# A change to a kernel

A Trainium2 kernel in raw Bass. Each change is traced through the code before it is run; then its result is given, and at the end why.

## The inputs

From the reference program:

~~~python
D_MODEL = 2048
BATCH = 1
SEQ = 512
DEPTH = 1
DEC_BATCH = 8
DEC_SEQ = 8
PAST_LEN = 2048
PAGE_SIZE = 128
ATT_WIDTH = D_MODEL // 2
SSM_WIDTH = D_MODEL - ATT_WIDTH
HEAD_DIM = 128
N_ATT_HEADS = ATT_WIDTH // HEAD_DIM
SSM_GROUP = 16
N_SSM_GROUPS = SSM_WIDTH // SSM_GROUP
SSM_STATE = 64
D_FF = 4 * D_MODEL
Q_BLOCK = 128
ALPHA = (2 * DEPTH) ** 0.25
BETA = (8 * DEPTH) ** -0.25
LN_EPS = 1e-5
N_MOD = 6
IN_COLS = 3 * ATT_WIDTH + N_ATT_HEADS + SSM_WIDTH
SCALE = HEAD_DIM ** -0.5
FORGET_BIAS_LO = 2.0
FORGET_BIAS_HI = 10.0
kernel_name = "fox_s5_parallel_heads_deepnorm_adaln_step"
~~~

The reference program's inputs, by name, type and shape:

~~~text
x_prompt: float32 [1, 512, 2048]
x_sample: float32 [8, 8, 2048]
c_prompt: float32 [1, 2048]
c_sample: float32 [8, 2048]
cache_k: float32 [1, 160, 128, 8, 128]
cache_v: float32 [1, 160, 128, 8, 128]
cache_logf: float32 [1, 160, 128, 8]
state_ssm_re: float32 [1, 8, 64, 64]
state_ssm_im: float32 [1, 8, 64, 64]
page_table: int32 [8, 16]
w_ada: float32 [1, 2048, 12288]
b_ada: float32 [1, 12288]
w_in: float32 [1, 2048, 4104]
b_f: float32 [1, 8]
w_o: float32 [1, 2048, 2048]
a_re: float32 [1, 64, 64]
a_im: float32 [1, 64, 64]
log_dt: float32 [1, 64]
b_re: float32 [1, 64, 64, 16]
b_im: float32 [1, 64, 64, 16]
c_re: float32 [1, 64, 16, 64]
c_im: float32 [1, 64, 16, 64]
d_skip: float32 [1, 64, 16]
w_glu: float32 [1, 64, 16, 32]
b_glu: float32 [1, 64, 32]
ln1_g: float32 [1, 2048]
ln1_b: float32 [1, 2048]
w_up: float32 [1, 2048, 8192]
w_down: float32 [1, 8192, 2048]
ln2_g: float32 [1, 2048]
ln2_b: float32 [1, 2048]
~~~

## The kernel

This version passes the check below. Parts that the changes do not touch are left out, as marked.

~~~python
import math
from contextlib import ExitStack
import concourse.bass as bass
from concourse import mybir
ALU = mybir.AluOpType
ACT = mybir.ActivationFunctionType
AX = mybir.AxisListType
F32 = mybir.dt.float32
F32R = mybir.dt.float32r
I32 = mybir.dt.int32
P = 128
D = 2048
KC = D // P
SEQ = 512
NB = 8
NQ = 8
NS = NB * NQ
NT = SEQ // P
TILES = NT + 1
# ... lines 20 to 28 left out
T = 8
NCH = SEQ // T
NJ = NCH + NB
# ... lines 32 to 45 left out
NR = 3
NW = 3
GK = 2
CW = 512
# ... lines 50 to 57 left out
def bank(t, c):
    if t < 3:
        return (2 if c % 2 == 0 or c < 8 else 5) + t
    return t - 3
def program(nc, a, o):
    with ExitStack() as ctx:
        base = 16512
        end = 229368
        def at(name, shape, off, dt=F32):
            n = 4
            for s in shape[1:]:
                n *= s
            assert base + off + n <= end, (name, base + off + n, end)
            return nc.alloc_sbuf_tensor_at(name, shape, dt, offset=base + off)
# ... lines 72 to 86 left out
        def B(name):
            return REUSED[name][1] if name in REUSED else 0
        def S(name):
            if name in REUSED:
                name = REUSED[name][0]
            if name not in sems:
                sems[name] = ctx.enter_context(nc.semaphore(name))
            return sems[name]
# ... lines 95 to 102 left out
        W0 = 20224
        ident = const("ident", [P, P])
# ... lines 105 to 115 left out
        mv = const("mv", [P, 2])
# ... lines 117 to 121 left out
        soft = const("soft", [P, 8])
# ... lines 123 to 126 left out
        SL = GK * CW * 4
# ... lines 128 to 132 left out
        xhi = at("xhi", [P, KC, SEQ], X0, F32R)
        xlo = at("xlo", [P, KC, SEQ], X0 + 32768, F32R)
        xsm = at("xsm", [P, KC, 2 * NS], X0 + 65536, F32R)
        R0 = X0 + 73728
        ps = [ctx.enter_context(nc.psum_tensor(f"ps{i}", [P, 512], F32)) for i in range(8)]
# ... lines 138 to 141 left out
        gate_d = scratch("gate_d", (2, P + NS, D))
# ... lines 143 to 154 left out
        csum = [at(f"csum{i}", [64, CW], R0 + 49152 + 2048 * i) for i in range(2)]
# ... lines 156 to 169 left out
        PJ = [("k", AW, 0), ("k", AW + CW, 1), ("q", 0, 0), ("q", CW, 1),
              ("v", 2 * AW, 0), ("v", 2 * AW + CW, 1), ("u", 3 * AW + H, 0), ("u", 3 * AW + H + CW, 1)]
        NGC = KC // GK
        def tile_rows(t):
            return P if t < NT else NS
        def split_act(e, g, gl, first, hid):
            e.wait_ge(S(f"raw_full{gl % NR}"), 16 * (g // NR) + 16)
            if not first:
                e.wait_ge(S("w_used"), g - NW + 1)
            nc.scalar.activation(whi[gl % NW][:, :, :], raw[gl % NR][:, :, :], ACT.Copy).then_inc(S("w_hi"), 1)
        def split_dve(e, g, gl):
            e.wait_ge(S("w_hi"), g + 1)
            nc.vector.tensor_tensor(wlo[gl % NW][:, :, :], raw[gl % NR][:, :, :],
                                    whi[gl % NW][:, :, :].bitcast(F32), ALU.subtract).then_inc(S("w_lo"), 1)
        def load_w(e, g, gl, src, first):
            if not first:
                e.wait_ge(S("w_lo"), g - NR + 1)
            e.dma_start(raw[gl % NR][:, :, :], src.rearrange("(k p) n -> p k n", p=P)).then_inc(
                S(f"raw_full{gl % NR}"), 16)
        def pe_chunk(e, c, g0, gl0, kinds, nk, hi, lo, sm, free, after=None, need=None):
            for gi in range(nk // GK):
                e.wait_ge(S("w_lo"), g0 + gi + 1)
                hw, lw = whi[(gl0 + gi) % NW], wlo[(gl0 + gi) % NW]
                for k2 in range(GK):
                    k = gi * GK + k2
                    for t in range(TILES):
                        if need is not None and t in (0, NT):
                            need(k, t)
                        if k == 0 and free is not None:
                            free(e, t)
                        acc = ps[bank(t, c)]
                        st, en = k == 0, k == nk - 1
                        if t < NT and kinds == "w":
                            n = slice(t * P, t * P + P)
                            nc.tensor.matmul(acc[:, :], hw[:, k2, n], hi[:, k, :], start=st, stop=False)
                            nc.tensor.matmul(acc[:, :], hw[:, k2, n], lo[:, k, :], start=False, stop=False)
                            mm = nc.tensor.matmul(acc[:, :], lw[:, k2, n], hi[:, k, :], start=False, stop=en)
                        elif t < NT:
                            n = slice(t * P, t * P + P)
                            nc.tensor.matmul(acc[:, :], hi[:, k, n], hw[:, k2, :], start=st, stop=False)
                            nc.tensor.matmul(acc[:, :], lo[:, k, n], hw[:, k2, :], start=False, stop=False)
                            mm = nc.tensor.matmul(acc[:, :], hi[:, k, n], lw[:, k2, :], start=False, stop=en)
                        else:
                            nc.tensor.matmul(acc[:, :], sm[:, k, :], hw[:, k2, :], start=st, stop=False)
                            mm = nc.tensor.matmul(acc[:, :], sm[:, k, :], lw[:, k2, :], start=False, stop=en)
                            if k2 == GK - 1:
                                mm.then_inc(S("w_used"), 1)
                        if en and t < NT:
                            mm.then_inc(S(f"acc{t}"), 1)
                if after is not None:
                    after(g0 + gi)
        def norm_dve(e, own, name, src, t, wait, rnd=0, dst=None, st=None):
# ... lines 222 to 232 left out
            nc.vector.tensor_scalar(rstd[0:r, 0:1], mv[0:r, 1:2], EPS, None, ALU.add).then_inc(S(name + "_var"), 1)
# ... lines 234 to 243 left out
        GROUPS = [(t, q) for t in range(NT) for q in range(4)] + [(NT, 0), (NT, 1)]
        def turn_pe(e, name, src, t, rnd=0):
            e.wait_ge(S(name + "_xn"), TILES * rnd + t + 1)
# ... lines 247 to 260 left out
        def turn_dve(e, own, name, t, shift, rnd=0):
# ... lines 262 to 290 left out
        def turn_src(i, rnd):
            t, _ = GROUPS[i]
            return (val2 if rnd else val)[i % 2][:, :].rearrange("p (k n) -> p k n", k=4 if t < NT else 8)
        def turn_act(e, name, i, rnd=0):
            e.wait_ge(S(name + "_val"), NGR * rnd + i + 1)
            nc.scalar.activation(turn_dst(i, 0), turn_src(i, rnd), ACT.Copy).then_inc(S(name + "_hi"), 1)
        def turn_pool(e, name, i, rnd=0):
            e.wait_ge(S(name + "_hi"), NGR * rnd + i + 1)
            nc.gpsimd.tensor_tensor(turn_dst(i, 1), turn_src(i, rnd), turn_dst(i, 0).bitcast(F32),
                                    ALU.subtract).then_inc(S(name + "_lo"), 1)
# ... lines 301 to 324 left out
        def gate_dma(e, ev):
# ... lines 326 to 334 left out
            e.dma_start(gate_d[i // 4, rows, cols], gstage[0:NS if sm else P, int(sm), :]).then_inc(S("gate_out"), 16)
            if sm and i < 7:
                bias_in(e, i + 1)
        def bias_in(e, i):
# ... lines 339 to 341 left out
            e.dma_start(badaw[:, :], a["b_ada"][0:1, col:col + CW]).then_inc(S("badaw_in"), 16)
# ... lines 343 to 411 left out
        def p_sp(e):
# ... lines 413 to 415 left out
            e.wait_ge(S("w_used"), NGT)
            for i, src in enumerate([qs_d, o["k_sample"][0].rearrange("b q h d -> (b q) (h d)"), us_d]):
                e.dma_start(tok[:, i, :], src).then_inc(S("tok_in"), 16)
# ... lines 419 to 425 left out
        def p_pool(e):
            own = owns["pool"]
            e.wait_ge(S("w_used"), NGT)
            nc.gpsimd.tensor_copy(hsel[:, :, :], ident[0:H, 0:H].unsqueeze(2).to_broadcast([H, H, P])).then_inc(
# ... lines 430 to 433 left out
            nc.gpsimd.tensor_copy(bgr[:, :, :, :], bgi[:, :, :].unsqueeze(2).to_broadcast([G, 2, T, GC])).then_inc(
# ... lines 435 to 450 left out
        def p_pe(e):
# ... lines 452 to 455 left out
            e.wait_ge(S("csum"), len(PJ))
# ... lines 457 to 474 left out
            nc.tensor.transpose(ps[5][0:NS, NT * H:NT * H + H], logf[:, SEQ:], ident[0:H, 0:H]).then_inc(S("lfT"), 1)
# ... lines 476 to 565 left out
        def p_act(e):
            for n in range(2 * NT):
# ... lines 568 to 571 left out
                nc.scalar.activation(kout[t % 2][:, hh * 512:hh * 512 + 512], ps[6 + n % 2][:, :], ACT.Copy).then_inc(
# ... lines 573 to 583 left out
            for h in range(H):
# ... lines 585 to 588 left out
                for i in range(NT):
                    n = 4 * h + i
                    e.wait_ge(S("p_t"), n + 1)
                    nc.scalar.activation(pT[h % 2][:, 0:i + 1, i * P:i * P + P],
                                         ps[4 + i % 2][:, 0:(i + 1) * P].rearrange("p (k n) -> p k n", n=P),
                                         ACT.Copy).then_inc(S("p_T"), 1)
                e.wait_ge(S("p_acc"), h + 1)
                nc.scalar.activation(qT[:, h, :], ps[6 + h % 2][:, :], ACT.Copy).then_inc(S("p_o"), 1)
# ... lines 597 to 710 left out
        def s_pe(e):
# ... lines 712 to 764 left out
            for b in range(16):
# ... lines 766 to 768 left out
                for q in range(4):
                    g = 4 * b + q
                    gp, r = g // 2, g % 2
                    acc = ps[2 + b % 4][:, q * NJ:q * NJ + NJ]
# ... lines 773 to 797 left out
        def s_pool(e):
# ... lines 799 to 806 left out
            for k in range(2):
# ... lines 808 to 813 left out
                nc.gpsimd.tensor_tensor(Y[1][:, gs, :, :], Y[1][:, gs, :, :], ytmp[1][:, :, :, :],
                                        ALU.subtract).then_inc(S("Y_im"), 1)
# ... lines 816 to 824 left out
            for g in range(G):
                if g >= 2:
                    e.wait_ge(S("bd_used"), g - 1)
                nc.gpsimd.tensor_tensor(
                    bd[g % 2][:, :, :, :],
                    wrep[:, g, :].rearrange("p (h e) -> p h e", h=2).unsqueeze(2).to_broadcast([P, 2, T, GC]),
                    m8[:, :].unsqueeze(1).unsqueeze(3).to_broadcast([P, 2, T, GC]), ALU.mult).then_inc(S("bd"), 1)
# ... lines 832 to 860 left out
        V = nc.vector
# ... lines 862 to 1058 left out
        def s_act(e):
            p_done(e)
            for b in range(NX):
# ... lines 1062 to 1064 left out
                nc.scalar.activation(XT[b % 2][:, :, :], ps[6 + b % 2][:, :].rearrange("p (q n) -> p q n", q=4),
                                     ACT.Copy).then_inc(S("X_T"), 1)
            e.wait_ge(S("hs"), 1)
            e.wait_ge(S("Hz0"), 1)
            for r in range(2):
                rp = slice(r * 64, r * 64 + 64)
                nc.scalar.activation(Hz[rp, :, 1, r, 0:NCH], Hst[rp, 0:NCH, 1, :].rearrange("p j g -> p g j"),
                                     ACT.Copy).then_inc(S("Hz"), 1)
# ... lines 1073 to 1080 left out
        RING = 12
# ... lines 1082 to 1090 left out
        one = at("one", [P, PAGE], W0 + 73728)
# ... lines 1092 to 1119 left out
        def cache_pages(e, ns):
            loads = page_list()
            e.wait_ge(S("pages_in"), 16)
            for n in ns:
                cache, b, k, _ = loads[n]
# ... lines 1125 to 1127 left out
                if k < PAGES:
                    c = b * PAGES + k
                    r = e.value_load(pages[0:1, c:c + 1], min_val=0, max_val=NPOOL - 1)
                    dst, src = pg[n % RING][:, :], a[cache][0][bass.ds(r, 1)].rearrange("o p h d -> (o p) (h d)")
                else:
                    dst, src = pg[n % RING][0:NQ, :], o["v_sample"][0, b].rearrange("q h d -> q (h d)")
                e.dma_start(dst, src).then_inc(S(f"page{n % RING}"), 16)
# ... lines 1135 to 1138 left out
        def d_pool(e):
# ... lines 1140 to 1161 left out
            e.wait_ge(S("D"), B("D") + 1)
            e.dma_start(d_d[:, :, :], pre[:, :, :]).then_inc(S("D_out"), 16)
            e.wait_ge(S("D_out"), B("D_out") + 16)
            for b in range(NB):
# ... lines 1166 to 1173 left out
                nc.gpsimd.tensor_tensor(dlo[:, :], draw[:, :], dhi[:, :].bitcast(F32), ALU.subtract).then_inc(
                    S("d_lo"), 1)
        def d_pe(e):
# ... lines 1177 to 1184 left out
            def turn(i, pages_):
                for x in pages_:
                    e.wait_ge(S(f"page{x % RING}"), B(f"page{x % RING}") + 16 * (x // RING) + 16)
                for h in range(H):
# ... lines 1189 to 1191 left out
                    for k, x in enumerate(pages_):
                        mm = nc.tensor.transpose(ps[KTB[h % 4]][:, k * P:k * P + P], pg[x % RING][:, h * DH:h * DH + DH],
                                                 ident[:, :])
                    mm.then_inc(S("kturn_d"), 1)
            def score(i):
# ... lines 1197 to 1203 left out
                for half in range(2):
                    acc = ps[3 + half]
                    nc.tensor.matmul(acc[:, :], sel[:, half, :], dhi[:, cols], start=True, stop=False)
                    nc.tensor.matmul(acc[:, :], sel[:, half, :], dlo[:, cols], start=False, stop=True)
                    for j in range(4):
                        h = 4 * half + j
                        mm = nc.tensor.matmul(acc[32 * j:32 * j + NQ, :], qTs[:, h, b * NQ:b * NQ + NQ],
                                              KT[i % 2][:, h, :], start=False, stop=True, skip_group_check=True)
                mm.then_inc(S("s_done"), 1)
                if i % KG == KG - 1:
                    if b:
                        e.wait_ge(S("n_ev"), B("n_ev") + b)
                    for half in range(2):
                        acc = ps[2][:, 256 + 8 * half:264 + 8 * half]
                        cols = slice(b * NQ, b * NQ + NQ)
                        nc.tensor.matmul(acc, sel[:, half, :].bitcast(F32), nfc[:, SEQ + b * NQ:SEQ + b * NQ + NQ],
                                         start=True, stop=True, skip_group_check=True)
                        for j in range(4):
                            h = 4 * half + j
                            mm = nc.tensor.matmul(acc[32 * j:32 * j + NQ, :], qTs[:, h, cols], kTs[:, h, cols],
                                                  start=False, stop=True, skip_group_check=True)
                    mm.then_inc(S("n_acc"), 1)
            def values(b, xs):
# ... lines 1227 to 1233 left out
                def turn_p(k):
# ... lines 1235 to 1238 left out
                    for half in range(2):
                        c = half * P
                        mm = nc.tensor.transpose(ps[PTB[m % 2]][0:rows, c:c + P], sc[b % 2][:, half, k * P:k * P + rows],
                                                 ident[:, :])
# ... lines 1243 to 1260 left out
                for half in range(2):
                    mm = nc.tensor.transpose(ps[7][:, half * P:half * P + P], outO[:, half, :], ident[:, :])
# ... lines 1263 to 1275 left out
            e.wait_ge(S("D"), B("D") + 1)
# ... lines 1277 to 1283 left out
        def kt_evac(e, i, odd):
            if i >= 2:
                e.wait_ge(S("s_done"), B("s_done") + i - 1)
            for h in range(odd, H, 2):
# ... lines 1288 to 1290 left out
                else:
                    nc.scalar.activation(KT[i % 2][:, h, :], ps[KTB[h % 4]][:, :], ACT.Copy).then_inc(S("kt_a"), 1)
        def d_act(e):
# ... lines 1294 to 1297 left out
            for i in range(NG):
# ... lines 1299 to 1304 left out
                for half in range(2):
                    nc.scalar.activation(sc[b % 2][:, half, i % KG * 512:i % KG * 512 + 512],
                                         ps[3 + half][:, :], ACT.Copy).then_inc(S("s_cp"), 1)
# ... lines 1308 to 1316 left out
        def d_dve(e):
# ... lines 1318 to 1330 left out
            V.tensor_tensor(pre[:, :, :], offs[:, :].unsqueeze(2).to_broadcast([P, H, PAGE]), pre[:, :, :],
                            ALU.subtract).then_inc(S("D"), 1)
# ... lines 1333 to 1352 left out
            for i in range(NG):
# ... lines 1354 to 1361 left out
                if i % KG == KG - 1:
# ... lines 1363 to 1365 left out
                    V.tensor_tensor(sc[b % 2][:, :, PAST:PAST + NQ],
                                    ps[2][:, 256:272].rearrange("p (a t) -> p a t", a=2),
                                    cm8[:, :].unsqueeze(1).to_broadcast([P, 2, NQ]), ALU.add).then_inc(S("n_ev"), 1)
# ... lines 1369 to 1374 left out
                    values(b - 1)
            e.wait_ge(S("exp"), B("exp") + 2 * NB)
            values(NB - 1)
        x1_d = scratch("x1_d", (SEQ + NS, D))
        yt = at("yt", [P, TILES, D], R0)
        xr = [[at(f"xr{i}_{t}", [P, CW], R0 + 40960 + 10240 * i + 2048 * t) for t in range(TILES)] for i in range(2)]
        gr = [[at(f"gr{i}_{k}", [P, CW], R0 + 61440 + 4096 * i + 2048 * k) for k in range(2)] for i in range(2)]
        grow = at("grow", [P, D], R0 + 40960)
# ... lines 1383 to 1393 stand in the diff
        x1t = [at(f"x1t{t}", [P, D], X0 + 32768 + 8192 * t) for t in range(TILES)]
# ... lines 1395 to 1404 stand in the diff
            e.wait_ge(S("d_lo"), NB)
        def weight_src(kind, q, x):
            rows = slice(q * GK * P, (q + 1) * GK * P)
            if kind == "o":
                return a["w_o"][0][rows, x * CW:x * CW + CW]
            if kind == "up":
                return a["w_up"][0][rows, x * CW:x * CW + CW]
            f, n = x
            return a["w_down"][0][f * CW + q * GK * P:f * CW + (q + 1) * GK * P, n * CW:n * CW + CW]
        def f_sp(e):
            d_done(e)
            for kind, c, g0, ng, x in WO + FN:
                for q in range(ng):
                    load_w(e, g0 + q, g0 + q, weight_src(kind, q, x), False)
        def stream(e, split, chunks, evac):
            todo = []
            for ch in chunks:
                for g in range(ch[2], ch[2] + ch[3]):
                    if todo and todo[0][2] + todo[0][3] + LAG - 1 <= g:
                        evac(todo.pop(0))
                    split(g)
# ... lines 1426 to 1431 stand in the diff
            own = owns["pool"]
            d_done(e)
            def rows_in(n):
                if n >= 2:
                    e.wait_ge(S("o_row"), n - 1)
                cs = slice(n * CW, n * CW + CW)
                for t in range(TILES):
                    src = x_p[t * P:t * P + P, cs] if t < NT else x_s[:, cs]
                    e.dma_start(xr[n % 2][t][0:tile_rows(t), :], src).then_inc(S(f"row_in{n % 2}"), 16)
                e.dma_start(gr[n % 2][0][:, :], gate_d[0, 0:P, cs]).then_inc(S(f"row_in{n % 2}"), 16)
                e.dma_start(gr[n % 2][1][0:NS, :], gate_d[0, P:P + NS, cs]).then_inc(S(f"row_in{n % 2}"), 16)
            mix_low(e, nc.gpsimd, (2, 3, 5), "mix_lo")
            mix_ready(e)
            for n in range(4):
                rows_in(n)
            e.wait_ge(S("o_row"), 4)
            e.dma_start(grow[:, :], a["ln1_g"].to_broadcast([P, D])).then_inc(S("gb_in"), 16)
            e.dma_start(brow[:, :], a["ln1_b"].to_broadcast([P, D])).then_inc(S("gb_in"), 16)
            for t in range(TILES):
                e.wait_ge(S("x1"), B("x1") + t + 1)
                e.dma_start(x1_d[row_src(t), :], yt[0:tile_rows(t), t, :]).then_inc(S("x1_out"), 16)
# ... lines 1453 to 1471 stand in the diff
                nc.gpsimd.tensor_tensor(y, y, brow2[0:tile_rows(t), :], ALU.add).then_inc(S("y_out"), 1)
                e.wait_ge(S("y_out"), B("y_out") + t + 1)
                dst = (o["y_prompt"][0, t * P:t * P + P] if t < NT else o["y_sample"].rearrange("b q d -> (b q) d"))
                e.dma_start(dst, yt[0:tile_rows(t), t, :]).then_inc(S("out"), 16)
            e.wait_ge(S("out"), 16 * TILES)
        def mix_part(i, lo):
            if i < 4:
                ks = slice(4 * i, 4 * i + 4)
                dst = (xhi, xlo)[lo][:, ks, :]
# ... lines 1481 to 1484 left out
            dst = xsm[:, 8 * i - 32:8 * i - 24, lo * NS:lo * NS + NS]
# ... lines 1486 to 1488 left out
        def mix_high(e, parts):
            for i in parts:
                dst, src = mix_part(i, 0)
                nc.scalar.activation(dst, src, ACT.Copy).then_inc(S("mix_hi"), 1)
        def mix_low(e, eng, parts, done):
            for i in parts:
                e.wait_ge(S("mix_hi"), B("mix_hi") + i + 1)
                dst, src = mix_part(i, 1)
                eng.tensor_tensor(dst, src, mix_part(i, 0)[0].bitcast(F32), ALU.subtract).then_inc(S(done), 1)
# ... lines 1498 to 1500 left out
        def f_act(e):
            d_done(e)
            mix_high(e, (4, 5))
            def split(g):
                split_act(e, g, g, False, None)
            def evac_o(ch):
                _, c, g0, ng, n = ch
                e.wait_ge(S("w_used"), g0 + ng)
                if n == 0:
                    mix_ready(e)
                nc.scalar.activation(yt[0:NS, NT, n * CW:n * CW + CW], ps[bank(4, c)][64:128, :],
                                     ACT.Copy).then_inc(S("half"), 1)
            stream(e, split, WO, evac_o)
            for t in range(TILES):
                norm_act(e, "a", t, 1)
                norm_act(e, "a", t, 2)
                for i, (tt, _) in enumerate(GROUPS):
                    if tt == t:
                        turn_act(e, "a", i, 1)
            e.wait_ge(S("a_turn"), 2 * NGR)
            def evac_f(ch):
# ... lines 1522 to 1554 stand in the diff
            d_done(e)
            e.wait_ge(S("mix_hi"), B("mix_hi") + 6)
            mix_ready(e)
            def free(e, t, c=0):
                e.wait_ge(S("csum" if t == 4 else f"out{t}"), c - 1 if t < 3 else c)
            for _, c, g0, ng, n in WO:
                pe_chunk(e, c, g0, g0, "x", KC, xhi, xlo, xsm, lambda e, t, c=c: free(e, t, c))
            for t in range(NT):
                e.wait_ge(S(f"out{t}"), 12)
            e.wait_ge(S("csum"), 12)
            for t in range(TILES):
# ... lines 1566 to 1588 stand in the diff
            d_done(e)
            mix_low(e, nc.vector, (0, 1, 4), "mix_lo_v")
            def split(g):
                split_dve(e, g, g)
            def evac_o(ch):
                _, c, g0, ng, n = ch
                cs = slice(n * CW, n * CW + CW)
                e.wait_ge(S(f"row_in{n % 2}"), 112 * (n // 2) + 112)
                mix_ready(e)
                for t in (3, 4, 0, 1, 2):
                    y = yt[0:tile_rows(t), t, cs]
                    g = gr[n % 2][t // 4][0:tile_rows(t), :]
                    if t == 4:
                        e.wait_ge(S("half"), c + 1)
                        V.tensor_tensor(y, y, ps[bank(4, c)][0:NS, :], ALU.add).then_inc(S("csum"), 1)
                        e.wait_ge(S("csum"), c + 1)
                        own(V.tensor_tensor(y, y, g, ALU.mult))
                    else:
                        e.wait_ge(S(f"acc{t}"), c + 1)
                        V.tensor_tensor(y, ps[bank(t, c)][:, :], g, ALU.mult).then_inc(S(f"out{t}"), 1)
                        e.wait_ge(S(f"out{t}"), c + 1)
                    own(V.scalar_tensor_tensor(y, xr[n % 2][t][0:tile_rows(t), :], ALPHA, y, ALU.mult, ALU.add))
                    ins = V.bn_stats(stats5[0:tile_rows(t), t, n, :], y)
                ins.then_inc(S("o_row"), 1)
            stream(e, split, WO, evac_o)
            e.wait_ge(S("gb_in"), 32)
            for t in range(TILES):
                r = tile_rows(t)
# ... lines 1617 to 1622 left out
                    if t >= 2:
                        e.wait_ge(S("a_turn"), NGR + 4 * (t - 1))
                norm_dve(e, own, "a", y, t, ready, 2, xn2[t % 2][0:r, :]).then_inc(S("a_xn"), 1)
                turn_dve(e, own, "a", t, 3, 1)
            e.wait_ge(S("x1_out"), 16 * TILES)
            e.wait_ge(S("a_turn"), 2 * NGR)
            def evac_f(ch):
                kind, c, g0, ng, x = ch
                if kind == "up":
# ... lines 1632 to 1651 stand in the diff
                cs = slice(n * CW, n * CW + CW)
                for t in (3, 4, 0, 1, 2):
                    y = yt[0:tile_rows(t), t, cs]
                    src = ps[bank(t, c)][0:tile_rows(t), :]
                    if f:
                        e.wait_ge(S("y_acc2"), B("y_acc2") + 4 * (f - 1) + n + 1)
                    if t < 4:
                        e.wait_ge(S(f"acc{t}"), c + 1)
                    if f == 0:
                        ins = V.tensor_copy(y, src)
                    else:
                        ins = V.tensor_tensor(y, y, src, ALU.add)
                    if t < 4:
                        ins.then_inc(S(f"out{t}"), 1)
                    else:
                        ins.then_inc(S("csum"), 1)
                        e.wait_ge(S("csum"), c + 1)
                        V.tensor_tensor(y, y, csm[:, :], ALU.add).then_inc(S("csm_used"), 1)
                if f == NF - 1:
                    e.wait_ge(S("last_in"), 16 * (4 + TILES))
# ... lines 1672 to 1685 stand in the diff
                y = yt[0:r, t, :]
                own(norm_dve(e, own, "a", y, t, lambda: None, 3, None, stats5[0:r, t, :, :]))
                V.tensor_tensor(y, y, grow2[0:r, :], ALU.mult).then_inc(S("y_row"), 1)
        @block.sync
        def _(e):
            e.dma_start(crow[0:1, :], a["c_prompt"]).then_inc(S("c_in"), 16)
            e.dma_start(crow[1:1 + NB, :], a["c_sample"]).then_inc(S("c_in"), 16)
            e.dma_start(badar[:, :], a["b_ada"].rearrange("o (k p) -> (o k) p", p=P)).then_inc(S("bada_in"), 16)
            bias_in(e, 0)
            e.dma_start(bf[:, :], a["b_f"].rearrange("o h -> h o")).then_inc(S("bf_in"), 16)
            for n in range(ADA1):
                for q in range(NGC):
# ... lines 1698 to 1700 left out
                    e.dma_start((raw + adr)[g % 6][:, :, :],
                                wada[q * GK * P:(q + 1) * GK * P, n * CW:n * CW + CW].rearrange(
                                    "(k p) n -> p k n", p=P)).then_inc(S(ADA_FULL[g % 6]), 16)
            e.wait_ge(S("ada_used"), ADA1 * NGC)
            def load_p(g):
                col, q = PJ[g // NGC][1], g % NGC
                load_w(e, g, g, win[q * GK * P:(q + 1) * GK * P, col:col + CW], g < NR)
            for g in range(3):
                load_p(g)
            for x in range(NGP):
                for g in (2 * x, 2 * x + 1):
# ... lines 1712 to 1714 left out
                    e.dma_start(adr[g % 3][:, :, :],
                                wada[q * GK * P:(q + 1) * GK * P, n * CW:n * CW + CW].rearrange(
# ... lines 1717 to 1731 left out
        def _(e):
            own = owns["pool"] = Own(e, S("pool_own"))
            own(nc.gpsimd.memset(ident[:, :], 1.0))
            own(nc.gpsimd.affine_select(out=ident[:, :], in_=ident[:, :], compare_op=ALU.is_equal, fill=0.0,
# ... lines 1736 to 1750 left out
            iv = ident[:, :].rearrange("p (j i) -> p j i", j=4)
# ... lines 1752 to 1755 left out
            own(nc.gpsimd.tensor_copy(selp[:, :], scT[:, 0, 0:1].to_broadcast([P, P])))
            own(nc.gpsimd.tensor_copy(sels[:, :].rearrange("p (b q) -> p b q", b=NB),
                                      scT[:, 0, 1:9].unsqueeze(2).to_broadcast([P, NB, NQ])))
# ... lines 1759 to 1761 left out
            nc.gpsimd.memset(keep[:, SEQ:SEQ + NS].rearrange("p (b q) -> p b q", q=NQ)[:, :, 0:1],
                             0.0).then_inc(S("consts"), 1)
            def load_x(t):
                if t >= 2:
                    e.wait_ge(S("a_turn"), 4 * (t - 1))
                src = x_p[t * P:t * P + P, :] if t < NT else x_s
                e.dma_start(xrow[t % 2][0:tile_rows(t), :], src).then_inc(S(f"x_in{t % 2}"), 16)
            load_x(0)
            load_x(1)
            for i, (t, q) in enumerate(GROUPS):
                turn_pool(e, "a", i)
                if q == 3 and t + 2 < TILES:
# ... lines 1774 to 1780 left out
            nc.gpsimd.tensor_tensor(wfl[:, :, 0:H], wfr[:, :, :], wfh[:, :, 0:H].bitcast(F32),
                                    ALU.subtract).then_inc(S("wf"), 1)
            for c, (kind, col, half) in enumerate(PJ):
                hs = slice(half * CW, half * CW + CW)
                e.wait_ge(S("csum"), c + 1)
                dst = {"q": qs_d, "u": us_d, "k": o["k_sample"][0].rearrange("b q h d -> (b q) (h d)"),
                       "v": o["v_sample"][0].rearrange("b q h d -> (b q) (h d)")}[kind]
                e.dma_start(dst[:, hs], csum[c % 2][:, :]).then_inc(S(f"csum_out{c % 2}"), 16)
                if kind == "u":
                    for t in range(NT):
                        e.wait_ge(S(f"out{t}"), c + 1)
                        r0 = half * CW + t * P
# ... lines 1793 to 1806 left out
        def evac(c, t, eng, kind, half):
            src = ps[bank(t, c)]
            if kind in "qk":
                dst = (qT if kind == "q" else kT)[:, half * 4 + t, :]
            elif kind == "u":
                dst = ust[:, t, :, :]
                src = src[:, :].rearrange("p (j s) -> p s j", s=T)
            else:
                dst = vtok[:, t, half * CW:half * CW + CW]
            if kind != "u":
                src = src[:, :]
            if kind == "q":
                ins = (nc.scalar.mul(dst, src, SCALE) if eng == "a"
                       else nc.vector.tensor_scalar(dst, src, SCALE, None, ALU.mult))
            else:
                ins = (nc.scalar.activation(dst, src, ACT.Copy) if eng == "a" else nc.vector.tensor_copy(dst, src))
            ins.then_inc(S(f"out{t}"), 1)
        @block.scalar
        def _(e):
# ... lines 1826 to 1829 left out
            for n in range(ADA1):
# ... lines 1831 to 1833 left out
                nc.scalar.activation(gpart[n % 2][:, :], ps[n % 2][:, :], ACT.Copy).then_inc(S("ada_g"), 1)
            for t in range(TILES):
                if t >= 2:
                    norm_act(e, "a", t)
                for i, (tt, _) in enumerate(GROUPS):
# ... lines 1839 to 1848 left out
            for g in range(NGT + LAG):
                if g >= 6 and (g - 6) % 4 == 0:
                    n = ADA1 + (g - 6) // 4
                    e.wait_ge(S("ada_used"), NGC * (n + 1))
                    nc.scalar.activation(gpart[n % 2][:, :], ps[5 + n % 2][:, :], ACT.Copy).then_inc(S("ada_g"), 1)
                if g >= NGC + LAG - 1 and (g - LAG + 1) % NGC == 0:
                    c = (g - LAG + 1) // NGC - 1
                    kind, _, half = PJ[c]
                    e.wait_ge(S("w_used"), NGC * (c + 1))
                    if c >= 2:
                        e.wait_ge(S(f"csum_out{c % 2}"), 16 * (c // 2))
                    nc.scalar.activation(csum[c % 2][:, :], ps[bank(4, c)][64:128, :], ACT.Copy).then_inc(S("half"), 1)
# ... lines 1861 to 1864 left out
                if g < NGT:
                    split_act(e, g, g, g < NW, None)
# ... lines 1867 to 1871 left out
        def _(e):
# ... lines 1873 to 1916 left out
            for c, (kind, _, _) in enumerate(PJ):
                def free(e, t, c=c):
                    if c:
                        e.wait_ge(S("csum" if t == 4 else f"out{t}"), c)
# ... lines 1921 to 1929 left out
        def _(e):
# ... lines 1931 to 1960 left out
            nc.vector.tensor_tensor(logf[:, SEQ:], logf[:, SEQ:], ps[3][0:H, NS:2 * NS], ALU.add).then_inc(S("lg"), 1)
# ... lines 1962 to 1974 left out
            for g in range(NGT + LAG):
                if g >= 3 and g - 3 < NGP and ada_events(g - 3):
                    ada_evac(e, own, ada_events(g - 3))
                if g >= NGC + LAG - 1 and (g - LAG + 1) % NGC == 0:
                    c = (g - LAG + 1) // NGC - 1
                    kind, _, half = PJ[c]
                    e.wait_ge(S("half"), c + 1)
                    nc.vector.tensor_tensor(csum[c % 2][:, :], csum[c % 2][:, :], ps[bank(4, c)][0:64, :],
                                            ALU.add).then_inc(S("csum"), 1)
                    if kind == "u" and half == 1:
                        e.wait_ge(S("ust_out"), 64)
                    for t in (0, 2):
                        e.wait_ge(S(f"acc{t}"), c + 1)
# ... lines 1988 to 2016 left out
~~~

## The check

Each version is built for the chip and then run in the instruction-level simulator with its race detector on. The run must end, and the outputs must be finite and agree with the reference within bounds. A version can fail by a data race, a semaphore race, a deadlock, NaN or inf, wrong values, a read of memory that it has not written, or a refusal by the build. The simulator fills memory that was never written with NaN and refuses most reads of bytes that still belong to an earlier tile.

## Change 1, to the kernel above

~~~diff
--- before.py
+++ after.py
@@ -1383,11 +1383,13 @@
         brow = at("brow", [P, D], R0 + 49152)
         val2 = [at(f"val2_{i}", [P, CW], R0 + 57344 + 2048 * i) for i in range(2)]
         xn2 = [at(f"xn2_{i}", [P, D], W0 + 16384 + 8192 * i) for i in range(2)]
-        rhi = at("rhi", [P, 4, SEQ], R0 + 40960, F32R)
-        rlo = at("rlo", [P, 4, SEQ], R0 + 49152, F32R)
-        rsm = at("rsm", [P, 4, 2 * NS], R0 + 57344, F32R)
-        rv = [at(f"rv{t}", [P, SEQ], R0 + 59392 + 2048 * t) for t in range(4)]
-        csm = at("csm", [64, CW], R0 + 67584)
+        AD0 = W0 + (NR + 2 * NW) * SL
+        rhi = [at(f"rhi{i}", [P, 4, SEQ], R0 + 40960 + 16384 * i, F32R) for i in range(2)]
+        rlo = [at(f"rlo{i}", [P, 4, SEQ], (R0 + 49152, AD0)[i], F32R) for i in range(2)]
+        rv = [at(f"rv{i}", [P, 4, SEQ], (R0 + 49152, AD0)[i]) for i in range(2)]
+        rsm = [at(f"rsm{i}", [P, 4, 2 * NS], R0 + 65536 + 2048 * i, F32R) for i in range(2)]
+        csm = at("csm", [64, CW], AD0 + 8192)
+        csu = at("csu", [64, CW], AD0 + 10240)
         g2row = [at(f"g2row{k}", [P, D], X0 + 8192 * k) for k in range(2)]
         grow2 = at("grow2", [P, D], X0 + 16384)
         brow2 = at("brow2", [P, D], X0 + 24576)
@@ -1395,10 +1397,19 @@
         WO = [("o", 8 + n, 64 + 8 * n, 8, n) for n in range(4)]
         FN = []
         NF = FF // CW
+        def chunk(kind, ng, x):
+            FN.append((kind, 12 + len(FN), 96 + sum(ch[3] for ch in FN), ng, x))
+        chunk("up", 8, 0)
+        chunk("up", 8, 1)
         for f in range(NF):
-            FN.append(("up", 12 + 5 * f, 96 + 16 * f, 8, f))
             for n in range(4):
-                FN.append(("down", 13 + 5 * f + n, 104 + 16 * f + 2 * n, 2, (f, n)))
+                chunk("down", 2, (f, n))
+            if f + 2 < NF:
+                chunk("up", 8, f + 2)
+        RT = (3, 0, 1, 2)
+        UP_END = max(ch[2] + ch[3] for ch in FN if ch[0] == "up")
+        TURN_AT = {ch[2] + ch[3] + 3: ch[4] for ch in FN if ch[0] == "up"}
+        AFTER_UP = {ch[1] + 1: ch for ch in FN if ch[0] == "up"}
         def d_done(e):
             e.wait_ge(S("zr_in"), 16)
             e.wait_ge(S("o_ev"), B("o_ev") + NB)
@@ -1426,6 +1437,8 @@
                 todo.append(ch)
             for ch in todo:
                 evac(ch)
+        def up_chunk(f):
+            return next(ch[1] for ch in FN if ch[0] == "up" and ch[4] == f)
         def row_src(t):
             return slice(t * P, t * P + tile_rows(t))
         def f_pool(e):
@@ -1453,19 +1466,22 @@
                 for i, (tt, q) in enumerate(GROUPS):
                     if tt == t:
                         turn_pool(e, "a", i, 1)
+            def last_rows():
+                e.wait_ge(S("w_used"), UP_END)
+                e.dma_start(g2row[0][:, :], gate_d[1, 0:P, :]).then_inc(S("last_in"), 16)
+                e.dma_start(g2row[1][0:NS, :], gate_d[1, P:P + NS, :]).then_inc(S("last_in"), 16)
+                e.dma_start(grow2[:, :], a["ln2_g"].to_broadcast([P, D])).then_inc(S("last_in"), 16)
+                e.dma_start(brow2[:, :], a["ln2_b"].to_broadcast([P, D])).then_inc(S("last_in"), 16)
+                e.wait_ge(S("x1_out"), 16 * TILES)
+                for t in range(TILES):
+                    e.dma_start(x1t[t][0:tile_rows(t), :], x1_d[row_src(t), :]).then_inc(S("last_in"), 16)
             for f in range(NF):
-                for t in range(4):
-                    e.wait_ge(S("r_hi"), B("r_hi") + 4 * f + t + 1)
-                    nc.gpsimd.tensor_tensor(rlo[:, t, :], rv[t][:, :], rhi[:, t, :].bitcast(F32),
-                                            ALU.subtract).then_inc(S("r_lo"), 1)
-            e.wait_ge(S("w_used"), 96 + 16 * (NF - 1) + 8)
-            e.dma_start(g2row[0][:, :], gate_d[1, 0:P, :]).then_inc(S("last_in"), 16)
-            e.dma_start(g2row[1][0:NS, :], gate_d[1, P:P + NS, :]).then_inc(S("last_in"), 16)
-            e.dma_start(grow2[:, :], a["ln2_g"].to_broadcast([P, D])).then_inc(S("last_in"), 16)
-            e.dma_start(brow2[:, :], a["ln2_b"].to_broadcast([P, D])).then_inc(S("last_in"), 16)
-            e.wait_ge(S("x1_out"), 16 * TILES)
-            for t in range(TILES):
-                e.dma_start(x1t[t][0:tile_rows(t), :], x1_d[row_src(t), :]).then_inc(S("last_in"), 16)
+                if f == NF - 1:
+                    last_rows()
+                for i, t in enumerate(RT):
+                    e.wait_ge(S("r_hi"), B("r_hi") + 4 * f + i + 1)
+                    nc.gpsimd.tensor_tensor(rlo[f % 2][:, t, :], rv[f % 2][:, t, :],
+                                            rhi[f % 2][:, t, :].bitcast(F32), ALU.subtract).then_inc(S("r_lo"), 1)
             for t in range(TILES):
                 e.wait_ge(S("y_row"), B("y_row") + t + 1)
                 y = yt[0:tile_rows(t), t, :]
@@ -1522,33 +1538,37 @@
                 kind, c, g0, ng, x = ch
                 e.wait_ge(S("w_used"), g0 + ng)
                 if kind == "down":
-                    e.wait_ge(S("csm_used"), c - 12)
+                    e.wait_ge(S("csm_used"), 4 * x[0] + x[1])
                     nc.scalar.activation(csm[:, :], ps[bank(4, c)][64:128, :], ACT.Copy).then_inc(S("half"), 1)
                     return
                 f = x
                 if f:
-                    e.wait_ge(S("csm_used"), c - 12)
+                    e.wait_ge(S("rs_T"), f)
                 def relu(t):
                     e.wait_ge(S(f"acc{t}"), c + 1)
-                    if f:
-                        e.wait_ge(S("r_lo"), B("r_lo") + 4 * (f - 1) + t + 1)
-                    nc.scalar.activation(rv[t][:, :], ps[bank(t, c)][:, :], ACT.Relu).then_inc(S(f"out{t}"), 1)
-                def high(t):
-                    e.wait_ge(S("r_sq"), B("r_sq") + 4 * f + t + 1)
-                    nc.scalar.activation(rhi[:, t, :], rv[t][:, :], ACT.Copy).then_inc(S("r_hi"), 1)
-                relu(0)
-                nc.scalar.activation(csm[:, :], ps[bank(4, c)][64:128, :], ACT.Copy).then_inc(S("half"), 1)
-                relu(1)
+                    nc.scalar.activation(rv[f % 2][:, t, :], ps[bank(t, c)][:, :],
+                                         ACT.Relu).then_inc(S(f"out{t}"), 1)
+                def high(i):
+                    e.wait_ge(S("r_sq"), B("r_sq") + 4 * f + i + 1)
+                    nc.scalar.activation(rhi[f % 2][:, RT[i], :], rv[f % 2][:, RT[i], :],
+                                         ACT.Copy).then_inc(S("r_hi"), 1)
+                relu(RT[0])
+                nc.scalar.activation(csu[:, :], ps[bank(4, c)][64:128, :], ACT.Copy).then_inc(S("half"), 1)
+                relu(RT[1])
+                relu(RT[2])
                 high(0)
-                relu(2)
+                relu(RT[3])
                 high(1)
-                relu(3)
                 high(2)
                 high(3)
-                e.wait_ge(S("rs_T"), f + 1)
-                nc.scalar.activation(rsm[:, :, 0:NS], ps[bank(4, c)][:, 0:4 * NS].rearrange("p (k n) -> p k n", k=4),
-                                     ACT.Copy).then_inc(S("rs_hi"), 1)
-            stream(e, split, FN, evac_f)
+            def split_f(g):
+                if g in TURN_AT:
+                    f = TURN_AT[g]
+                    e.wait_ge(S("rs_T"), f + 1)
+                    nc.scalar.activation(rsm[f % 2][:, :, 0:NS], ps[bank(0, up_chunk(f))][:, 0:4 * NS].rearrange(
+                        "p (k n) -> p k n", k=4), ACT.Copy).then_inc(S("rs_hi"), 1)
+                split(g)
+            stream(e, split_f, FN, evac_f)
             for t in range(TILES):
                 norm_act(e, "a", t, 3)
         def f_pe(e):
@@ -1566,23 +1586,31 @@
                 turn_pe(e, "a", xn2[t % 2], t, 1)
             e.wait_ge(S("a_lo"), 2 * NGR)
             e.wait_ge(S("a_val"), 2 * NGR)
+            def sample_turn(c):
+                _, cu, _, _, f = AFTER_UP[c]
+                e.wait_ge(S("rs_sum"), f + 1)
+                e.wait_ge(S("out0"), cu + 1)
+                for b in range(4):
+                    mm = nc.tensor.transpose(ps[bank(0, cu)][:, b * NS:b * NS + NS], csu[:, b * P:b * P + P],
+                                             ident[0:NS, 0:NS])
+                mm.then_inc(S("rs_T"), 1)
             for kind, c, g0, ng, x in FN:
+                def after(g, c=c, g0=g0):
+                    if g == g0 and c in AFTER_UP:
+                        sample_turn(c)
+                def free_f(e, t, c=c):
+                    free(e, t, c)
+                    if t == 0 and c - 1 in AFTER_UP:
+                        e.wait_ge(S("rs_lo"), AFTER_UP[c - 1][4] + 1)
                 if kind == "up":
-                    pe_chunk(e, c, g0, g0, "w", KC, xhi, xlo, xsm, lambda e, t, c=c: free(e, t, c))
-                    f = x
-                    e.wait_ge(S("rs_sum"), f + 1)
-                    for b in range(4):
-                        mm = nc.tensor.transpose(ps[bank(4, c)][:, b * NS:b * NS + NS], csm[:, b * P:b * P + P],
-                                                 ident[0:NS, 0:NS])
-                    mm.then_inc(S("rs_T"), 1)
+                    pe_chunk(e, c, g0, g0, "w", KC, xhi, xlo, xsm, free_f, after)
                 else:
                     def need(k, t, f=x[0]):
-                        if t == 0:
-                            e.wait_ge(S("r_lo"), B("r_lo") + 4 * f + k + 1)
-                        elif k == 0:
+                        if k == 0 and t == 0:
+                            e.wait_ge(S("r_lo"), B("r_lo") + 4 * f + 4)
                             e.wait_ge(S("rs_lo"), f + 1)
-                    pe_chunk(e, c, g0, g0, "x", 4, rhi, rlo, rsm, lambda e, t, c=c: free(e, t, c), None,
-                             need if x[1] == 0 else None)
+                    i = x[0] % 2
+                    pe_chunk(e, c, g0, g0, "x", 4, rhi[i], rlo[i], rsm[i], free_f, after, need)
         def f_dve(e):
             own = owns["dve"]
             V = nc.vector
@@ -1632,20 +1660,17 @@
                     f = x
                     def square(t):
                         e.wait_ge(S(f"out{t}"), c + 1)
-                        nc.vector.tensor_tensor(rv[t][:, :], rv[t][:, :], rv[t][:, :], ALU.mult).then_inc(S("r_sq"), 1)
+                        r = rv[f % 2][:, t, :]
+                        V.tensor_tensor(r, r, r, ALU.mult).then_inc(S("r_sq"), 1)
+                    square(3)
+                    e.wait_ge(S("half"), c + 1)
+                    V.tensor_tensor(csu[:, :], csu[:, :], ps[bank(4, c)][0:NS, :], ALU.add).then_inc(S("csum"), 1)
                     square(0)
-                    e.wait_ge(S("half"), c + 1)
-                    own(V.tensor_tensor(csm[:, :], csm[:, :], ps[bank(4, c)][0:NS, :], ALU.add))
-                    V.scalar_tensor_tensor(csm[:, :], csm[:, :], 0.0, csm[:, :], ALU.max, ALU.mult).then_inc(
+                    square(1)
+                    e.wait_ge(S("csum"), c + 1)
+                    V.scalar_tensor_tensor(csu[:, :], csu[:, :], 0.0, csu[:, :], ALU.max, ALU.mult).then_inc(
                         S("rs_sum"), 1)
-                    for t in (1, 2, 3):
-                        square(t)
-                    e.wait_ge(S("rs_hi"), f + 1)
-                    V.tensor_tensor(rsm[:, :, NS:], ps[bank(4, c)][:, 0:4 * NS].rearrange("p (k n) -> p k n", k=4),
-                                    rsm[:, :, 0:NS].bitcast(F32), ALU.subtract).then_inc(S("rs_lo"), 1)
-                    e.wait_ge(S("rs_lo"), f + 1)
-                    V.tensor_copy(soft[:, 0:1], mv[:, 0:1]).then_inc(S("csum"), 1)
-                    V.tensor_copy(soft[:, 1:2], mv[:, 0:1]).then_inc(S("csm_used"), 1)
+                    square(2)
                     return
                 e.wait_ge(S("half"), c + 1)
                 f, n = x
@@ -1672,14 +1697,22 @@
                     for t in range(TILES):
                         y = yt[0:tile_rows(t), t, cs]
                         if t == 0:
-                            e.wait_ge(S("csm_used"), c - 11)
+                            e.wait_ge(S("csm_used"), 4 * f + n + 1)
                             e.wait_ge(S("out2"), c + 1)
                         own(V.tensor_tensor(y, y, g2row[t // 4][0:tile_rows(t), cs], ALU.mult))
                         own(V.scalar_tensor_tensor(y, x1t[t][0:tile_rows(t), cs], ALPHA, y, ALU.mult, ALU.add))
                         ins = V.bn_stats(stats5[0:tile_rows(t), t, n, :], y)
                     own(ins)
                 V.tensor_copy(soft[:, 2:3], mv[:, 0:1]).then_inc(S("y_acc2"), 1)
-            stream(e, split, FN, evac_f)
+            def split_f(g):
+                if g in TURN_AT:
+                    f = TURN_AT[g]
+                    e.wait_ge(S("rs_hi"), f + 1)
+                    V.tensor_tensor(rsm[f % 2][:, :, NS:], ps[bank(0, up_chunk(f))][:, 0:4 * NS].rearrange(
+                        "p (k n) -> p k n", k=4), rsm[f % 2][:, :, 0:NS].bitcast(F32), ALU.subtract).then_inc(
+                        S("rs_lo"), 1)
+                split(g)
+            stream(e, split_f, FN, evac_f)
             e.wait_ge(S("y_acc2"), B("y_acc2") + 4 * NF)
             for t in range(TILES):
                 r = tile_rows(t)
~~~

### Trace

1. The diff, hunk by hunk.
- Tiles: `rhi`, `rlo`, `rv`, `rsm` become pairs. `rv[i]` and `rlo[i]` share an address. `csm` moves and `csu` is new; both sit above `AD0`.
- `FN` is reordered to up0, up1, down0, up2, down1 and so on. `UP_END`, `TURN_AT`, `AFTER_UP` and `up_chunk` are added.
- Pool: `last_rows` now runs before the last `r_lo` round. `rlo` goes by `f % 2` in `RT` order.
- ACT: relu order is 3,0,1,2. `csu` goes with `rs_T`. The `rsm` copy moves to `split_f`.
- PE: `sample_turn` runs after the first group of the following chunk, into `bank(0, cu)`. `free_f` and `need` are changed.
- DVE: squares are reordered, `csu` is summed with `csum`, the `rsm` low part moves to `split_f`, and the `csm_used` count changes.

2. Space. `SL` = 2*512*4 = 4096, so `AD0` = 20224 + 9*4096 = 57088. `csu` ends at 57088 + 12288 = 69376. The highest R0 tile is `rsm1`, ending at R0+69632, exactly where `gr[1][1]` ended before (61440+4096+2048+2048). That end passes in the base code, so the arena limit holds. The definition of X0 is left out. R0 = X0+73728 with end 229368-16512 = 212856 gives X0 ≤ 69496, and twelve slots of 4096 above W0 give 69376, so `csu` fits just below X0 if the three `adr` slots fill that gap. Line 132 is not shown.

3. Old contents of these bytes. `rhi0` lies on `grow`, `rv0` on `brow`, and `rhi1` on `val2`. ACT waits `a_turn` at 2*NGR, and PE waits `a_lo` and `a_val` at 2*NGR before any FN chunk. Every relu waits `acc{t}`, hence after those readers. `AD0` held ada weights, and the f-phase starts behind `d_done`. Closed as far as printed.

4. Numbering by hand. up0: c=12, g 96..103. up1: c=13, g 104..111. down(0,n): c=14..17, g 112..119. up2: c=18, g 120..127. down(1,n): c=19..22. up15: c=83, g 328..335. down14: c=84..87. down15: c=88..91, ending at 352. `UP_END` = 336. `TURN_AT` keys are 107, 115, 131, ..., 339, all below 352, so each turn is reached in `stream`.

5. Does `split_f` hang at g=107? `stream` runs evac(up0) at g = 103+LAG, before that g's split. LAG is left out, but the passing code bounds it: split(107) waits `w_used` ≥ 105, meaning group 104 done, which needs bank 0 and 1 freed by evac(up0). So LAG ≤ 4 and the evac precedes the turn. ACT then waits `rs_T` ≥ 1. PE group 104 needs `w_lo` ≥ 105 (DVE split 104, already issued), `out3` ≥ 13, `csum` ≥ 13 and `out0` ≥ 12, all from evacuations already issued. `sample_turn(13)` then needs `rs_sum` ≥ 1 and `out0` ≥ 13, from the same evac. DVE waits `rs_hi`, which ACT gives. No cycle.

6. A middle trip, up2 (end 128). PE group 128 is down(1,0): it needs `r_lo` ≥ 8 and `rs_lo` ≥ 2, supplied by up1 at g=115 and its highs. After group 128 the transposes run. Group 130 (c=20) stops at t=0 on `rs_lo` ≥ 3. ACT at g=131 waits `rs_T` ≥ 3, available from group 128, then DVE gives `rs_lo`, and split(131) needs only `w_used` ≥ 129. It proceeds. For up1, c=15 waits `rs_lo` ≥ 2, from the turn at 115, likewise.

7. Banks of the turn. up0 uses `bank(0,12)`=2. Chunk 13 uses 5,6,7,0,1, so the transposes do not meet an open accumulation. `out0` ≥ cu+1 says relu has read the bank. ACT reads after `rs_T`, DVE after `rs_hi`, and the next writer c=cu+2 (same parity) waits `rs_lo` ≥ f+1 at t=0.

8. Could `out0` be met by the wrong increment, since ACT and DVE both raise it? Before up2 stands down(0,3), raised by DVE. PE's t=0 free for c=18 waits only `out0` ≥ 17, one chunk back. However, DVE issues evac(c=17) at g=119+LAG ≤ 123, before split(123). ACT's up2 relu waits `w_used` ≥ 128, so `w_lo` through group 127, raised by later DVE instructions. The Trainium skill's VectorE queue is strict FIFO, so the earlier increment is in. In the other direction, DVE's `square` waits `out{t}` ≥ c+1 before any down evac. Ordered.

9. Reuse of pairs. relu of up f writes `rv[f%2]`, which is also `rlo[f%2]`, read by down(f-2). up2 follows down(0,3) on PE, and relu waits `w_used` ≥ 128 and `acc{t}` ≥ 19, so those matmuls are complete. `rhi` and `rsm` follow the same order; `rsm` is written still later.

10. In-place low part. Pool computes `rlo = rv - rhi` over the bytes of `rv`, element for element with identical patterns, after `r_hi`, which means ACT has read `rv` and DVE has squared it. Squares run 3,0,1,2 and `high(i)` waits 4f+i+1 using `RT[i]`, so the index and count agree. `high(0)` before `relu(RT[3])` needs only square(3). The PE wait `r_lo` ≥ 4f+4 covers all four.

11. `csu`. ACT writes it after `rs_T` ≥ f, when the former transposes have read it. DVE adds after `half` ≥ c+1, waits `csum` ≥ c+1 before the in-place relu-square, and PE waits `rs_sum`. ACT reads partitions 64..127 of bank 1 and DVE later 0..63. `csum` rises once per chunk from 12, so `free` still holds.

12. `csm`. `csm_used` now rises only in down chunks: after (f,n) it is 4f+n+1. ACT waits 4f+n, and the last loop waits 4f+n+1. Of the removed dummy copies on `soft`, the `csum` one is replaced by the increment on the `csu` add, and the `csm_used` one is dropped for up chunks.

13. Last trip. Pool at f=15 waits `w_used` ≥ 336, then overwrites xhi and xlo. All ups are complete there, because the counter rises on the last matmul of the group. PE's down14 needs only earlier `r_lo`, so Pool's wait cannot block it. down15 waits `r_lo` ≥ 64, which Pool gives once up15's highs arrive. Closed.

14. Operands: Pool touches SBUF only, the DVE subtract has one PSUM input, and transposes are [64,128] to [128,64] with `ident[0:NS,0:NS]`.

15. Weighing. The riskiest new access is the transpose into `bank(0, cu)` amid the next chunk, closed by `e.wait_ge(S("out0"), cu + 1)` and by `free_f`'s `rs_lo` wait. The unseen placement near X0 leaves a small doubt. No fault was found, and the forecast is that the version passes.

Verdict before the run: it passes the check (chance of passing: 88 in 100).

### Result

The version passed the check. It also gave the right result on a Trainium2 chip.

## Why change 1 passed

A near version was refused by the build:

~~~text
AssertionError: scalar_tensor_tensor: in0 and in1 cannot both be in PSUM; an instruction reads at most one non-scalar input from PSUM (copy one to SBUF first)
  line 1703, in f_dve: stream(e, split_f, FN, evac_f)
  line 1434, in stream: evac(todo.pop(0))
  line 1653, in evac_f: square(3)
  line 1651, in square: V.scalar_tensor_tensor(rlo[f % 2][:, t, :].bitcast(F32), src, 0.0, src, ALU.max,
~~~

From that version to this one (the hunks that bear on the fault; one other is left out):

~~~diff
--- before.py
+++ after.py
@@ -1387,4 +1387,5 @@
         rhi = [at(f"rhi{i}", [P, 4, SEQ], R0 + 40960 + 16384 * i, F32R) for i in range(2)]
         rlo = [at(f"rlo{i}", [P, 4, SEQ], (R0 + 49152, AD0)[i], F32R) for i in range(2)]
+        rv = [at(f"rv{i}", [P, 4, SEQ], (R0 + 49152, AD0)[i]) for i in range(2)]
         rsm = [at(f"rsm{i}", [P, 4, 2 * NS], R0 + 65536 + 2048 * i, F32R) for i in range(2)]
         csm = at("csm", [64, CW], AD0 + 8192)
@@ -1544,9 +1545,21 @@
                 if f:
                     e.wait_ge(S("rs_T"), f)
+                def relu(t):
+                    e.wait_ge(S(f"acc{t}"), c + 1)
+                    nc.scalar.activation(rv[f % 2][:, t, :], ps[bank(t, c)][:, :],
+                                         ACT.Relu).then_inc(S(f"out{t}"), 1)
+                def high(i):
+                    e.wait_ge(S("r_sq"), B("r_sq") + 4 * f + i + 1)
+                    nc.scalar.activation(rhi[f % 2][:, RT[i], :], rv[f % 2][:, RT[i], :],
+                                         ACT.Copy).then_inc(S("r_hi"), 1)
+                relu(RT[0])
                 nc.scalar.activation(csu[:, :], ps[bank(4, c)][64:128, :], ACT.Copy).then_inc(S("half"), 1)
-                for t in RT:
-                    e.wait_ge(S(f"out{t}"), c + 1)
-                    nc.scalar.activation(rhi[f % 2][:, t, :], rlo[f % 2][:, t, :].bitcast(F32),
-                                         ACT.Copy).then_inc(S("r_hi"), 1)
+                relu(RT[1])
+                relu(RT[2])
+                high(0)
+                relu(RT[3])
+                high(1)
+                high(2)
+                high(3)
             def split_f(g):
                 if g in TURN_AT:
@@ -1647,8 +1660,7 @@
                     f = x
                     def square(t):
-                        e.wait_ge(S(f"acc{t}"), c + 1)
-                        src = ps[bank(t, c)][:, :]
-                        V.scalar_tensor_tensor(rlo[f % 2][:, t, :].bitcast(F32), src, 0.0, src, ALU.max,
-                                               ALU.mult).then_inc(S(f"out{t}"), 1)
+                        e.wait_ge(S(f"out{t}"), c + 1)
+                        r = rv[f % 2][:, t, :]
+                        V.tensor_tensor(r, r, r, ALU.mult).then_inc(S("r_sq"), 1)
                     square(3)
                     e.wait_ge(S("half"), c + 1)
~~~

The easiest place to break is the up-chunk ReLU-square, whose value here leaves PSUM before VectorE multiplies it by itself. `relu` on ScalarE takes `ps[bank(t, c)][:, :]` as its only tensor input and writes `rv[f % 2][:, t, :]` in SBUF. `square` then runs `V.tensor_tensor(r, r, r, ALU.mult)` with `r` in SBUF.

The near version skipped `rv` and gave VectorE `src = ps[bank(t, c)][:, :]` as both tensor inputs of `scalar_tensor_tensor`. The message names that call and states the rule: at most one non-scalar input from PSUM. The Trainium skill's PSUM page gives the reason: VectorE reads a second PSUM tensor as zeros, without an error.

`rv[i]` shares its bytes with `rlo[i]`, so order matters as well. `relu` raises `out{t}`, `square` waits `out{t}` at c + 1 and raises `r_sq`, `high` waits `r_sq` and raises `r_hi`, and Pool waits `r_hi` before its in-place subtraction. The earlier `rlo` readers are finished, because the evacuation waits `e.wait_ge(S("w_used"), g0 + ng)`.

The transposes into `bank(0, cu)` are held by `out0` at cu + 1, and the bank's next chunk by `rs_lo`.

The trace in hindsight. The forecast was right. Step 10 decided the shared `rv`/`rlo` bytes, and steps 7 and 9 the turn bank and the buffer pairs. Step 14 tests the PSUM input rule on the subtract only; it does not list `square`, whose inputs are both SBUF.

Step 8 is false in "one chunk back": `out0` at 17 counts chunks 0 to 16, so for c=18 it covers chunk 16, two chunks back. The ordering found there still holds.

Step 2 rested on the unprinted X0, step 5 on the unprinted LAG, and step 3 on left-out lines. The pass settles that the layout was accepted and that the interleaved order did not deadlock in this check.

To carry over. When a VectorE elementwise step is moved to read a matmul result, count its tensor inputs in PSUM: using the same bank slice twice still makes two. If the SBUF copy shares bytes with a later output, follow the semaphores from each reader to the overwrite.
